# A change to a kernel

A Trainium2 kernel in raw Bass. Each change is traced through the code before it is run; then its result is given, and at the end why.

## The inputs

From the reference program:

~~~python
D_MODEL = 1024
BATCH = 1
SEQ = 128
DEPTH = 2
DEC_BATCH = 1
DEC_SEQ = 128
PAST_LEN = 128
GRID_W = 64
HEAD_DIM = 64
W_GROUP = D_MODEL // 4
H_GDN = W_GROUP // HEAD_DIM
H_RET = W_GROUP // HEAD_DIM
H_NAT = W_GROUP // HEAD_DIM
SC_WIDTH = W_GROUP
GDN_CONV = 3
SC_CONV = 3
CHUNK = 64
WIN_ROWS = 8
WIN_COLS = 16
QBLOCK = 128
ROPE_BASE = 10000.0
N_GROUPS = 4
EXPERTS_PER_GROUP = 8
N_EXPERTS = N_GROUPS * EXPERTS_PER_GROUP
TOP_K = 2
EXPERT_FF = 256
EPS = 1e-6
IN_SIZES = (3 * W_GROUP, W_GROUP, 2 * H_GDN, 2 * H_GDN, 3 * W_GROUP, W_GROUP, 3 * W_GROUP, 3 * SC_WIDTH)
IN_WIDTH = 3 * W_GROUP + W_GROUP + 4 * H_GDN + 4 * W_GROUP + 3 * W_GROUP + 3 * SC_WIDTH
kernel_name = 'hybrid_diffusion_parallel_heads_step'
~~~

The reference program's inputs, by name, type and shape:

~~~text
x_prompt: float32 [1, 128, 1024]
x_sample: float32 [1, 128, 1024]
state_gdn: float32 [1, 2, 2, 4, 64, 64]
state_ret: float32 [1, 2, 2, 4, 64, 64]
cache_nat_k: float32 [1, 2, 128, 4, 64]
cache_nat_v: float32 [1, 2, 128, 4, 64]
c: float32 [1, 1024]
c_ctx: float32 [1024]
ada_w: float32 [2, 1024, 6144]
ada_b: float32 [2, 6144]
norm_mix_w: float32 [2, 1024]
norm_ffn_w: float32 [2, 1024]
w_in: float32 [2, 1024, 3600]
gdn_conv_w: float32 [2, 3, 768]
gdn_a_log: float32 [2, 2, 4]
gdn_dt_bias: float32 [2, 2, 4]
gdn_norm_w: float32 [2, 64]
ret_gamma_logit: float32 [2, 2, 4]
nat_q_norm_w: float32 [2, 64]
nat_k_norm_w: float32 [2, 64]
nat_rpb: float32 [2, 4, 15, 31]
sc_conv_w: float32 [2, 3, 256]
w_out: float32 [2, 1024, 1024]
router_group_w: float32 [2, 1024, 4]
router_group_b: float32 [2, 4]
router_expert_w: float32 [2, 1024, 32]
router_expert_b: float32 [2, 32]
moe_w_gate: float32 [2, 32, 1024, 256]
moe_w_up: float32 [2, 32, 1024, 256]
moe_w_down: float32 [2, 32, 256, 1024]
~~~

## The kernel

This version passes the check below. Parts that the changes do not touch are left out, as marked.

~~~python
import math
from contextlib import ExitStack
import numpy as np
import concourse.bass as bass
from concourse import mybir
F32 = mybir.dt.float32
I32 = mybir.dt.int32
F32R = mybir.dt.float32r
ACT = mybir.ActivationFunctionType
ALU = mybir.AluOpType
AX = mybir.AxisListType
P = 128
D_MODEL, DEPTH = 1024, 2
KT = D_MODEL // P
NS = 2
TOK = NS * P
HEADS, HD = 4, 64
GRID_W, WIN_ROWS, WIN_COLS = 64, 8, 16
N_GROUPS, PER_GROUP, FF = 4, 8, 256
N_EXPERTS = N_GROUPS * PER_GROUP
QUAD, CAP = 4, 32
QUADS = N_EXPERTS // QUAD
PIECES = 4
PIECE_DMAS = (2, 2, 1, 1)
ROUTER = N_GROUPS + N_EXPERTS
EPS = 1e-6
BIG = 1e30
QK_SCALE = HD ** -0.5
LEVELS = 7
RING, SLOT = 4, 6144
ADA_SLOTS, IN_SLOTS, OUT_SLOTS = 8, 5, 3
HEAD_SLOTS = ADA_SLOTS + IN_SLOTS + OUT_SLOTS
ADA_TILES = 6
ADA_FIRST = 3
ADA_UNITS = ADA_TILES * KT
def ada_piece(s, level):
    own = ADA_FIRST + (2 if s == 0 else 4)
    if level < 0:
        return own, 0, 2 * ADA_UNITS // 3
    if level == 0:
        return own, 2 * ADA_UNITS // 3, ADA_UNITS // 3
    if s == 0:
        return ADA_FIRST + 3, (level - 1) * (ADA_UNITS // 6), ADA_UNITS // 6
    return None, 0, 0
def inverse_count(s, level, g, transposed, lowest):
    per_group = 4 * (LEVELS - 1 - lowest) + 2
    if level == LEVELS - 1:
        return s * per_group + per_group - 1 + g
    return s * per_group + 4 * (level - lowest) + 2 * g + 1 + transposed
def head_landed(l, n):
    j = n % RING
    return l * (16 * HEAD_SLOTS // RING + 16 * PIECE_DMAS[j] * QUADS) + 16 * (n // RING + 1)
def piece_landed(l, q, i):
    return l * (16 * HEAD_SLOTS // RING + 16 * PIECE_DMAS[i] * QUADS) + 16 * HEAD_SLOTS // RING + 16 * PIECE_DMAS[i] * (q + 1)
def ada_load(i):
    return i if i < ADA_FIRST else i + IN_SLOTS
def in_load(i):
    return ADA_FIRST + i
def out_load(i):
    return ADA_SLOTS + IN_SLOTS + i
TOKCOLS = 16 + 2 * HEADS * HD
OUT_TILES = (4, 2, 2)
assert HEAD_SLOTS % RING == 0 and PIECES == RING and QUAD * CAP == P and QUAD * SLOT == RING * SLOT
def layout(*parts):
    at, out = 0, {}
    for name, width in parts:
        out[name] = slice(at, at + width)
        at += width
    return out, at
CONST, CONST_W = layout(
    ("ident", P), ("zeros", P), ("ones", P), ("blockones", P), ("upto_f", P), ("upto_b", P),
    ("after_f", P), ("after_b", P), ("rot", P), ("cos", P), ("sin", P), ("lag_f", P), ("lag_b", P),
    ("cross_f", P), ("cross_b", P), ("colmask", GRID_W), ("fold", 2 * ADA_TILES), ("idx", 2), ("prio", PER_GROUP),
    ("levels", 2 * LEVELS * P))
PARAM, PARAM_W = layout(
# ... lines 76 to 79 left out
ARENA, ARENA_W = layout(
# ... lines 81 to 83 left out
GROUP_W = 8 * 512
PER = dict(
# ... lines 86 to 88 left out
    qk_sq=1, qk_mm=1, qk_rs=1, qk_dve=1, pad_act=1, pad_pool=1, gpad_act=1, gpad_pool=1, rope_mm=1, rope_dve=1, rpad_act=1, rpad_pool=1,
    p_hi=12, p_lo=12, zeroed=2, param_dma=16, layer_done=1,
    nat_mm=1, nat_max=1, nat_exp=1, nat_p=1, nat_tr=1, nat_pt=1, nat_o=1, nat_out=1,
    ret_exp=1, ret_mm=1, ret_a=1, ret_kt=1, ret_kd=1, ret_o=1, ret_sf=1, ret_st=1, ret_og=1,
    ret_mean=1, ret_sq=1, ret_var=1, ret_rs=1, ret_out=1,
    vnp_zero=1, gr_mm=8, gr_mask=4, gr_exp=4, gr_dec=4, gcol_mm=2, gcol_exp=2, vt_mm=2, vt_act=2,
    ks_mm=2, z_dve=2, inv_c=28, inv_dmm=28, inv_dev=24, inv_umm=44, inv_upd=52,
    vn_mm=4, vn_dve=4, qd_g=1, qd_mm=1, qd_exp=1, qd_dve=1, kd_dve=1, gs_mm=1, gs_st=1, go_mm=2, go_dve=2,
    gn_sq=1, gn_mm=1, gn_rs=1, gn_out=1,
    out_mm=3, res_dve=3, route_mm=1, route_exp1=1, route_d1=1, route_exp2=1, route_d2=1, route_dve=1,
    h_hi=1, h_lo=1, route_oh=1, ht_mm=4, ht_act=4, rank_mm=1, flag=1, sel=4, selw=4,
    ga_mm=16, ga_act=8, ga_dve=8, st_mm=8, st_act=8, silu=8, act_dve=8, tr_mm=8, act_t=8,
    d_mm=8, y_act=8, y_dve=8, sc_mm=8, piece_mm=32, y_mm=4,
)
def build_trunk(nc, src, dst):
    with ExitStack() as ctx:
        def sb(name, *shape):
            return ctx.enter_context(nc.sbuf_tensor(name, list(shape), F32))
        def two_types(name, *shape):
            with nc.sbuf_tensor(name, list(shape), F32) as plain:
                pass
            rounded = ctx.enter_context(nc.sbuf_tensor(name + "_r", list(shape), F32R))
            return plain, rounded
        with nc.sbuf_tensor("ring_all", [P, RING * SLOT], F32) as ring_all:
            pass
        ring, ring_r = zip(*(two_types(f"ring{j}", P, SLOT) for j in range(RING)))
        xT = sb("xT", P, KT, TOK)
        hT, hT_r = two_types("hT", P, KT, TOK)
# ... lines 117 to 143 left out
        most = ctx.enter_context(nc.sbuf_tensor("most", [P, 1], I32))
        ps = ctx.enter_context(nc.psum_tensor("ps", [P, 8, 512], F32))
        sem = {name: ctx.enter_context(nc.semaphore(name)) for name in PER}
        slot_in = [ctx.enter_context(nc.semaphore(f"slot_in{j}")) for j in range(RING)]
        const_in = ctx.enter_context(nc.semaphore("const_in"))
        cond_in = ctx.enter_context(nc.semaphore("cond_in"))
        cond_zero = ctx.enter_context(nc.semaphore("cond_zero"))
        cond_e = ctx.enter_context(nc.semaphore("cond_silu"))
        state_out = ctx.enter_context(nc.semaphore("state_out"))
        kv_out = ctx.enter_context(nc.semaphore("kv_out"))
        y_out = ctx.enter_context(nc.semaphore("y_out"))
        gen = {name: ctx.enter_context(nc.semaphore("gen_" + name))
               for name in ("go", "in", "gu", "silu", "act", "tr", "t")}
        chain_dve = ctx.enter_context(nc.semaphore("chain_dve"))
        chain_act = ctx.enter_context(nc.semaphore("chain_act"))
        def C(name):
            return const[:, CONST[name]]
        def Q(name):
            return param[:, PARAM[name]]
        def A(name):
            return arena[:, ARENA[name]]
        def bc(ap, *shape):
            return ap.broadcast_to([P, *shape])
# ... lines 167 to 183 left out
        def group(g, part):
            at = g0 + g * GROUP_W + part * 512
            return arena[:, at:at + 512].rearrange("p (h c) -> p h c", h=HEADS)
# ... lines 187 to 189 left out
        qdec = arena[:, tail + 1024:tail + 1536].rearrange("p (g j c) -> p g j c", g=2, j=2)
        assert tail + 1536 <= ARENA_W
        MOE, MOE_W = layout(
            ("norm2", 2048), ("ht", 2 * D_MODEL), ("sel", 2 * N_EXPERTS * CAP), ("selw", 2 * N_EXPERTS * CAP), ("xg", 2 * D_MODEL),
            ("sel_t", 2 * TOK), ("g_silu", FF), ("gat", FF), ("act_t", FF), ("ysb", D_MODEL),
            ("mask", 2 * N_EXPERTS), ("rank", 2 * N_EXPERTS), ("gen_t", 2 * TOK))
        assert MOE_W <= ARENA_W
        def M(name):
            return arena[:, MOE[name]]
        h_lo = hT_r[:]
        ph_hi, pw_hi = (arena_r[:, ARENA["gpad"]].rearrange("p (k t) -> p k t", k=KT),
                        [arena_r[:, at:at + 2048].rearrange("p (k n) -> p k n", k=KT) for at in (ARENA["norm"].start, ARENA["npad"].start)])
        ht = M("ht").rearrange("p (s n) -> p s n", s=2)
        sel, selw = (M(name).rearrange("p (s e c) -> p s e c", s=2, e=N_EXPERTS) for name in ("sel", "selw"))
        sel_cols, selw_cols = (M(name).rearrange("p (s n) -> p s n", s=2) for name in ("sel", "selw"))
        xg = M("xg").rearrange("p (b k c) -> p b k c", b=2, k=KT)
        sel_t = M("sel_t").rearrange("p (b t) -> p b t", b=2)
        g_silu, gat, act_t, ysb = M("g_silu"), M("gat"), M("act_t"), M("ysb")
        mask, rank = (M(name).rearrange("p (s e) -> p s e", s=2) for name in ("mask", "rank"))
        gen_t = M("gen_t").rearrange("p (k t) -> p k t", k=2)
        piece_at = (0, 8192, 16384, 20480)
        def up_gate(i, e, k):
            slot = ring_all[:, piece_at[i]:piece_at[i] + 8192].rearrange("p (e w k n) -> p e w k n", e=QUAD, w=2, k=4)
            return slot[:, e, :, k, :]
        def down_rows(kk, e, half):
            slot = ring_all[:, piece_at[2 + kk]:piece_at[2 + kk] + 4096].rearrange("p (e h n) -> p e h n", e=QUAD, h=2)
            return slot[:, e, half, :]
        norm2 = arena[:, 0:2048]
        nat_s = norm[:, 0:1536]
        nat_t = A("raw")[:, 0:1536]
        ef = arena[:, ARENA["sb"].start:ARENA["sb"].start + 512].rearrange("p (h c) -> p h c", h=HEADS)
        eb = arena[:, ARENA["sb"].start + 512:ARENA["sb"].start + 1024].rearrange("p (h c) -> p h c", h=HEADS)
        qx = arena[:, ARENA["ub"].start:ARENA["ub"].start + 512].rearrange("p (d j c) -> p d j c", d=2, j=2)
        ret_a = norm[:, 0:1024].rearrange("p (s h c) -> p s h c", s=2, h=HEADS)
        ret_kd = norm[:, 1024:1536].rearrange("p (d n) -> p d n", d=2)
        upto = [C("upto_f"), C("upto_b")]
        after = [C("after_f"), C("after_b")]
        s_gdn = Q("s_gdn").rearrange("p (d j c) -> p d j c", d=2, j=2)
        s_ret = Q("s_ret").rearrange("p (d j c) -> p d j c", d=2, j=2)
        ck = Q("ck").rearrange("p (h c) -> p h c", h=HEADS)
        cv = Q("cv").rearrange("p (h c) -> p h c", h=HEADS)
        def bank(b, width=512):
            return ps[:, b, 0:width]
        def heads(ap):
            return ap.rearrange("p (h c) -> p h c", h=HEADS)
        def unit_slot(v):
            return 1 + v // 3, slice(v % 3 * 2 * P, (v % 3 + 1) * 2 * P)
        def tiles768(ap, cols):
            return ap.rearrange("p (k n) -> p k n", k=KT)[:, :, cols]
        def proj_bank(u):
            return (u + 2) % 8
        block = ctx.enter_context(nc.Block())
        def rise(layer, name, n):
            return layer * PER[name] + n
        class Links:
            def __init__(self):
                self.count = 0
            def next(self):
                self.count += 1
                return self.count
            def restart(self):
                self.count = 0
        @block.sync
        def _(sp):
            sp.dma_start(condT, src["condT"]).then_inc(cond_in, 16)
            def ring_in(n, what):
                rows, width = what
                sp.dma_start(ring[n % RING][:, 0:width], rows).then_inc(slot_in[n % RING], 16)
            loads = [None] * HEAD_SLOTS
            for i in range(ADA_SLOTS):
                loads[ada_load(i)] = ("ada_w", i, SLOT, "ada_mm", i + 1)
            for i in range(IN_SLOTS):
                loads[in_load(i)] = ("w_feat", i - 1, SLOT, "proj_mm", 3 * i + 3)
            loads[in_load(0)] = ("w_tok", None, KT * TOKCOLS, "proj_mm", 3)
            for i in range(OUT_SLOTS):
                loads[out_load(i)] = ("w_out", sum(OUT_TILES[:i]) * KT * P, OUT_TILES[i] * KT * P, "out_mm", i + 1)
            def head_slot(l, i):
                name, part, width, _, _ = loads[i]
                if name == "w_tok":
                    return src[name][l], width
                if name == "w_out":
                    return src[name][l][:, part:part + width], width
                return src[name][l, part], width
            def slot_free(l, i):
                if i < HEAD_SLOTS:
                    _, _, _, name, n = loads[i]
                    sp.wait_ge(sem[name], rise(l, name, n))
                else:
                    sp.wait_ge(sem["piece_mm"], rise(l, "piece_mm", i - HEAD_SLOTS + 1))
            def piece_in(i, four):
                to = ring_all[:, piece_at[i]:piece_at[i] + (8192 if i < 2 else 4096)]
                if i < 2:
                    for w in range(2):
                        rows = four[:, :, w * 2048 + i * 1024:w * 2048 + (i + 1) * 1024].rearrange("e p r -> p e r")
                        sp.dma_start(to.rearrange("p (e w r) -> p e w r", e=QUAD, w=2)[:, :, w, :], rows).then_inc(slot_in[i], 16)
                else:
                    rows = four[:, :, 4096 + (i - 2) * D_MODEL:4096 + (i - 1) * D_MODEL].rearrange("e p r -> p e r")
                    sp.dma_start(to.rearrange("p (e r) -> p e r", e=QUAD), rows).then_inc(slot_in[i], 16)
            for l in range(DEPTH):
                for i in range(HEAD_SLOTS):
                    if i >= RING:
                        slot_free(l, i - RING)
                    elif l > 0:
                        last = max(p for p in range(PIECES) if piece_at[p] < (i + 1) * SLOT)
                        slot_free(l - 1, HEAD_SLOTS + N_EXPERTS - PIECES + last)
                    ring_in(i, head_slot(l, i))
                    if l == 0 and i == 0:
                        sp.dma_start(xT[:], src["xT"]).then_inc(const_in, 16)
                        sp.dma_start(const[:], src["const"]).then_inc(const_in, 16)
                    if i == RING - 1:
                        if l > 0:
                            sp.wait_ge(sem["layer_done"], l + 1)
                        sp.dma_start(param[:], src["param"][l]).then_inc(sem["param_dma"], 16)
                for i in range(PIECES):
                    for j in range(piece_at[i] // SLOT, (piece_at[i] + (8192 if i < 2 else 4096) - 1) // SLOT + 1):
                        slot_free(l, HEAD_SLOTS - RING + j)
                    piece_in(i, src["moe"][l, 0:QUAD])
                with sp.Fori(1, QUADS) as turn:
                    e4 = turn * QUAD
                    for i in range(PIECES):
                        sp.wait_ge(sem["piece_mm"], e4 + (l * PER["piece_mm"] + i - PIECES + 1))
                        piece_in(i, src["moe"][l, bass.ds(e4, QUAD)])
            sp.wait_ge(sem["layer_done"], DEPTH + 1)
            sp.dma_start(dst["yT"], xT[:]).then_inc(y_out, 16)
            sp.wait_ge(y_out, 16)
        @block.tensor
        def _(pe):
            mm = nc.tensor.matmul
            def in_slot(l, i):
                pe.wait_ge(slot_in[i % RING], head_landed(l, i))
            with pe.Fori(0, DEPTH) as l:
                pe.wait_ge(cond_e, 1)
                pe.wait_ge(sem["layer_done"], rise(l, "layer_done", 1))
                def ada(i, bank_in, units=range(ADA_UNITS)):
                    if units[0] == 0:
                        in_slot(l, ada_load(i))
                    slot = ring[ada_load(i) % RING][:]
                    for u in units:
                        m, k = divmod(u, KT)
                        lead = 2 * (ADA_TILES - 1 - m)
                        j = 32 * (k % 4)
                        last = mm(ps[j:j + 32, bank_in, 0:P], condp[:, k, lead:lead + 32], slot[:, k * 768 + m * P:k * 768 + (m + 1) * P],
                                  start=u < 4, stop=u >= ADA_UNITS - 4, tile_position=(0, j), skip_group_check=True)
                    if units[-1] == ADA_UNITS - 1:
                        last.then_inc(sem["ada_mm"], 1)
                def ada_transpose(i, bank_out):
                    pe.wait_ge(const_in, 32)
                    pe.wait_ge(sem["ada_row"], rise(l, "ada_row", i + 1))
                    mm(ps[:, bank_out, 0:2 * ADA_TILES], adarow[:], C("fold"),
                       start=True, stop=True).then_inc(sem["ada_tr"], 1)
                def norm_sum(squares, part, bank_in, tiles):
                    pe.wait_ge(sem["norm_sq"], rise(l, "norm_sq", part))
                    for k in tiles:
                        last = mm(bank(bank_in, TOK), C("ones"), squares[:, k * TOK:(k + 1) * TOK], start=k == 0, stop=k == KT - 1)
                    if tiles[-1] == KT - 1:
                        last.then_inc(sem["norm_mm"], 1)
# ... lines 346 to 465 left out
                def half_blocks(out, h, left, right):
                    for c in range(2):
                        part = slice(HD * c, HD * (c + 1))
                        last = mm(ps[part, out, h * P + HD * c:h * P + HD * (c + 1)], left[:, h, part], right[:, h, part],
                                  start=True, stop=True, tile_position=(0, HD * c), skip_group_check=True)
                    return last
# ... lines 472 to 631 left out
                mm(ps[:, 1, 64:96], C("ones"), mask[:, 1], start=False, stop=True).then_inc(sem["rank_mm"], 1)
                def piece_here(q, i):
                    pe.wait_ge(slot_in[i], piece_landed(l, q, i))
                def gather(q):
                    pe.wait_ge(sem["sel"], rise(l, "sel", q // 2 + 1))
                    for half in range(2):
                        for k in range(4):
                            for s in range(NS):
                                at = (4 * half + k) * P
                                last = mm(ps[:, 5 + half, k * P:(k + 1) * P], ht[:, s, at:at + P], sel_cols[:, s, q * P:(q + 1) * P],
                                          start=s == 0, stop=s == 1)
                        last.then_inc(sem["ga_mm"], 1)
                def weights_turned(q):
                    pe.wait_ge(sem["selw"], rise(l, "selw", q // 2 + 1))
                    if q > 0:
                        pe.wait_ge(sem["st_act"], rise(l, "st_act", q))
                    for s in range(NS):
                        last = nc.tensor.transpose(ps[:, 7, TOK + s * P:TOK + (s + 1) * P], selw_cols[:, s, q * P:(q + 1) * P], ident)
                    last.then_inc(sem["st_mm"], 1)
                def gate_up(q):
                    pe.wait_ge(sem["ga_act"], rise(l, "ga_act", q + 1))
                    pe.wait_ge(sem["ga_dve"], rise(l, "ga_dve", q + 1))
                    for i in range(2):
                        piece_here(q, i)
                        for k in range(4):
                            for e in range(QUAD):
                                rows = slice(CAP * e, CAP * (e + 1))
                                last = mm(ps[rows, 4, :].rearrange("p (w n) -> p w n", w=2), xg[:, q % 2, 4 * i + k, rows], up_gate(i, e, k),
                                          start=i + k == 0, stop=i == 1 and k == 3, tile_position=(0, CAP * e), skip_group_check=True)
                        last.then_inc(sem["piece_mm"], 1)
                def down(q):
                    for kk in range(2):
                        piece_here(q, 2 + kk)
                        for half in range(2):
                            for e in range(QUAD):
                                rows = slice(CAP * e, CAP * (e + 1))
                                last = mm(ps[rows, 5 + half, :], act_t[:, kk * P + CAP * e:kk * P + CAP * (e + 1)], down_rows(kk, e, half),
                                          start=kk == 0, stop=kk == 1, tile_position=(0, CAP * e), skip_group_check=True)
                            if kk == 1 and half == 0:
                                last.then_inc(sem["d_mm"], 1)
                        last.then_inc(sem["piece_mm"], 1)
                def scatter(q):
                    for f in range(KT):
                        if f == 0:
                            pe.wait_ge(sem["y_act"], rise(l, "y_act", q + 1))
                            pe.wait_ge(sem["st_act"], rise(l, "st_act", q + 1))
                        if f == 4:
                            pe.wait_ge(sem["y_dve"], rise(l, "y_dve", q + 1))
                        last = mm(ps[:, f // 2, (f % 2) * TOK:(f % 2 + 1) * TOK], ysb[:, f * P:(f + 1) * P], sel_t[:, q % 2, :],
                                  start=q == 0 and f % 2 == 0, stop=q == QUADS - 1, skip_group_check=True)
                        if q == QUADS - 1 and f % 2:
                            last.then_inc(sem["y_mm"], 1)
                    if q < QUADS - 1:
                        last.then_inc(sem["sc_mm"], 1)
                pe.wait_ge(const_in, 32)
                pe.wait_ge(sem["flag"], rise(l, "flag", 1))
                fullest = pe.value_load(most[0:1, 0:1], min_val=0, max_val=TOK)
                with pe.If(fullest < CAP + 1):
                    pe.wait_ge(sem["ht_act"], rise(l, "ht_act", 4))
                    gather(0)
                    weights_turned(0)
                    for q in range(QUADS):
                        gate_up(q)
                        if q < QUADS - 1:
                            gather(q + 1)
                            weights_turned(q + 1)
                        pe.wait_ge(sem["act_dve"], rise(l, "act_dve", q + 1))
                        pe.wait_ge(sem["st_act"], rise(l, "st_act", min(q + 2, QUADS)))
                        for kk in range(2):
                            last = nc.tensor.transpose(ps[:, 7, kk * P:(kk + 1) * P], gat[:, kk * P:(kk + 1) * P], ident)
                        last.then_inc(sem["tr_mm"], 1)
                        pe.wait_ge(sem["act_t"], rise(l, "act_t", q + 1))
                        if q < QUADS - 1:
                            pe.wait_ge(sem["ga_act"], rise(l, "ga_act", q + 2))
                            pe.wait_ge(sem["ga_dve"], rise(l, "ga_dve", q + 2))
                        down(q)
                        scatter(q)
                    pe.sem_inc(sem["sc_mm"], 1)
                with pe.Else():
                    pe.wait_ge(sem["ht_act"], rise(l, "ht_act", 4))
                    pe.wait_ge(sem["selw"], rise(l, "selw", 4))
                    for q in range(QUADS - 1):
                        for i in range(PIECES):
                            piece_here(q, i)
                            pe.sem_inc(sem["piece_mm"], 1)
                    for i in range(PIECES):
                        piece_here(QUADS - 1, i)
                    pe.sem_inc(gen["go"], 1)
                    for b in range(4):
                        mm(bank(b), C("zeros"), const[:, 0:512], start=True, stop=True, skip_group_check=True)
                    w_gu = ring[0][:, 0:4096].rearrange("p (w k n) -> p k w n", w=2, k=KT)
                    w_d = ring[0][:, 4096:6144].rearrange("p (k n) -> p k n", k=2)
                    with pe.Fori(0, N_EXPERTS) as e:
                        pe.wait_ge(gen["in"], 16)
                        pe.sem_clear(gen["in"])
                        for s in range(NS):
                            for k in range(KT):
                                last = mm(bank(4 + s).rearrange("p (w n) -> p w n", w=2), hT[:, k, s * P:(s + 1) * P], w_gu[:, k],
# ... lines 730 to 732 left out
                        for s in range(NS):
                            for kk in range(2):
                                last = nc.tensor.transpose(ps[:, 7, kk * TOK + s * P:kk * TOK + (s + 1) * P],
                                                           xg[:, s, kk, :], ident)
                        last.then_inc(gen["tr"], 1)
                        pe.wait_ge(gen["t"], e + 1)
                        for f in range(KT):
                            for kk in range(2):
                                last = mm(ps[:, f // 2, (f % 2) * TOK:(f % 2 + 1) * TOK], w_d[:, kk, f * P:(f + 1) * P], gen_t[:, kk, :],
                                          start=False, stop=True, skip_group_check=True)
                        last.then_inc(gen["go"], 1)
                    pe.wait_ge(gen["go"], N_EXPERTS + 1)
                    for name in gen:
                        pe.sem_clear(gen[name])
                    pe.sem_inc(sem["piece_mm"], PIECES)
# ... lines 748 to 750 left out
        def _(act):
# ... lines 752 to 756 left out
            with act.Fori(0, DEPTH) as l:
# ... lines 758 to 760 left out
                def square_sums():
                    at = 0
                    for i, tiles in enumerate(OUT_TILES):
                        act.wait_ge(sem["res_dve"], rise(l, "res_dve", i + 1))
                        go(norm2[:, at * TOK:(at + tiles) * TOK], xT[:, at:at + tiles, :].rearrange("p k t -> p (k t)"),
                           ACT.Square).then_inc(sem["norm_sq"], 1)
                        at += tiles
                def inverse_rms(n):
                    act.wait_ge(sem["norm_mm"], rise(l, "norm_mm", n))
                    go(rstd[:], bank(1 if n == 1 else 5, TOK), ACT.Ln, bias=EPS, scale=1.0 / D_MODEL).then_inc(chain_act, 1)
                    act.wait_ge(chain_act, links.next())
                    go(rstd[:], rstd[:], ACT.Exp, scale=-0.5).then_inc(sem["norm_rs"], 1)
                def modulate(n):
                    act.wait_ge(sem["h_scaled"], rise(l, "h_scaled", n + 1))
                    which, sh = (0, 0) if n == 1 else (1, 24)
                    for k in range(4):
                        for s in range(NS):
                            t = hT[:, k, s * P:(s + 1) * P]
                            last = go(t, t, ACT.Identity, bias=adaT[:, sh + k, s:s + 1], scale=scale1[:, which, k, s:s + 1])
                    last.then_inc(sem["h_act"], 1)
                def ada_rows(i, bank_in):
                    act.wait_ge(sem["ada_mm"], rise(l, "ada_mm", i + 1))
                    if i > 0:
                        act.wait_ge(sem["ada_tr"], rise(l, "ada_tr", i))
                    go(adarow[:], ps[:, bank_in, 0:P], ACT.Copy).then_inc(sem["ada_row"], 1)
# ... lines 786 to 793 left out
                def unit_high(v):
                    i, cols = unit_slot(v)
                    if v % 3 == 0:
                        n = in_load(i)
                        act.wait_ge(slot_in[n % RING], head_landed(l, n))
                    if v > 1:
                        act.wait_ge(sem["proj_mm"], rise(l, "proj_mm", v + 2))
                    go(pw_hi[v % 2], tiles768(ring[in_load(i) % RING][:], cols), ACT.Copy).then_inc(sem["p_hi"], 1)
                def copy_unit(u, out, how=ACT.Copy):
                    act.wait_ge(sem["proj_mm"], rise(l, "proj_mm", u + 1))
                    go(out, bank(proj_bank(u)), how).then_inc(sem["proj_act"], 1)
# ... lines 805 to 923 left out
                links.restart()
                def gathered(q):
                    act.wait_ge(sem["ga_mm"], rise(l, "ga_mm", 2 * q + 1))
                    go(xg[:, q % 2, 0:4, :].rearrange("p k c -> p (k c)"), bank(5), ACT.Copy).then_inc(sem["ga_act"], 1)
                    act.wait_ge(sem["st_mm"], rise(l, "st_mm", q + 1))
                    go(sel_t[:, q % 2, :], ps[:, 7, TOK:2 * TOK], ACT.Copy).then_inc(sem["st_act"], 1)
                act.wait_ge(const_in, 32)
                act.wait_ge(sem["flag"], rise(l, "flag", 1))
                fullest = act.value_load(most[0:1, 0:1], min_val=0, max_val=TOK)
                with act.If(fullest < CAP + 1):
                    gathered(0)
                    for q in range(QUADS):
                        act.wait_ge(sem["piece_mm"], rise(l, "piece_mm", PIECES * q + 2))
                        go(g_silu, bank(4, FF), ACT.Silu).then_inc(sem["silu"], 1)
                        if q < QUADS - 1:
                            gathered(q + 1)
                        act.wait_ge(sem["d_mm"], rise(l, "d_mm", q + 1))
                        if q > 0:
                            act.wait_ge(sem["sc_mm"], rise(l, "sc_mm", q))
                        go(ysb[:, 0:512], bank(5), ACT.Copy).then_inc(sem["y_act"], 1)
                with act.Else():
                    with act.Fori(0, N_EXPERTS) as e:
                        act.wait_ge(gen["go"], e + 1)
                        act.dma_start(ring[0][:], src["moe"].rearrange("l e p n -> (l e) p n")[bass.ds(l * N_EXPERTS + e, 1)].rearrange("o p n -> (o p) n"))\
                           .then_inc(gen["in"], 16)
                        for s in range(NS):
                            act.wait_ge(gen["gu"], e * 2 + (s + 1))
                            go(xg[:, s, 2:4, :].rearrange("p k c -> p (k c)"), bank(4 + s, FF), ACT.Silu).then_inc(gen["silu"], 1)
                    for name in ("ga_act", "st_act", "silu", "y_act"):
                        act.sem_inc(sem[name], PER[name])
        @block.vector
        def _(dve):
            V = nc.vector
            tt, ts, stt, copy = V.tensor_tensor, V.tensor_scalar, V.scalar_tensor_tensor, V.tensor_copy
            V.memset(natm[:], 0.0).then_inc(sem["layer_done"], 1)
            dve.wait_ge(const_in, 32)
            with dve.Fori(0, DEPTH) as l:
                links = Links()
                dve.wait_ge(sem["layer_done"], rise(l, "layer_done", 1))
# ... lines 963 to 966 left out
                def ada_columns(i, bank_out):
                    dve.wait_ge(sem["ada_tr"], rise(l, "ada_tr", i + 1))
                    m = slice(ADA_TILES * i, ADA_TILES * (i + 1))
                    tt(adaT[:, m, :], ps[:, bank_out, 0:2 * ADA_TILES].rearrange("p (m s) -> p m s", s=NS),
                       bc(Q("ada_b")[:, m].unsqueeze(2), ADA_TILES, NS), ALU.add).then_inc(sem["ada_dve"], 1)
                def norm_scale(n, at, name):
                    return stt(scale1[:, n], adaT[:, at:at + KT, :], 1.0, bc(Q(name).unsqueeze(2), KT, NS), ALU.add, ALU.mult)
# ... lines 974 to 1006 left out
                dve.wait_ge(chain_dve, links.next())
                stt(spa, spx, -1.0, spx, ALU.mult, ALU.max).then_inc(sem["sp_in"], 1)
                dve.wait_ge(sem["h_hi"], rise(l, "h_hi", 1))
                tt(h_lo, hT[:], ph_hi, ALU.subtract).then_inc(sem["h_lo"], 1)
                def unit_low(v):
                    dve.wait_ge(sem["p_hi"], rise(l, "p_hi", v + 1))
                    i, cols = unit_slot(v)
                    tt(tiles768(ring_r[in_load(i) % RING][:], cols), tiles768(ring[in_load(i) % RING][:], cols), pw_hi[v % 2],
                       ALU.subtract).then_inc(sem["p_lo"], 1)
                def conv_tap(tap, out, inp, taps, tiles):
                    for m in range(tiles):
                        k = taps[:, 3 * m + tap:3 * m + tap + 1]
                        t = inp[:, m, :, tap:tap + P]
                        o = out(m)
                        last = ts(o, t, k, None, ALU.mult) if tap == 0 else stt(o, t, k, o, ALU.mult, ALU.add)
                    return last
# ... lines 1023 to 1034 left out
                dve.wait_ge(sem["sp_act"], rise(l, "sp_act", 1))
                stt(spx, spx, 0.0, spe, ALU.max, ALU.add).then_inc(chain_dve, 1)
                dve.wait_ge(chain_dve, links.next())
                stt(gdec[:], spx[:, 0:16].rearrange("p (s n) -> p s n", s=2), -1.0, bc(nega[:].unsqueeze(1), 2, 8), ALU.mult, ALU.mult)
# ... lines 1039 to 1085 left out
                dve.wait_ge(chain_dve, links.next())
                V.tensor_reduce(natm[:], nat_s.rearrange("p (n k) -> p n k", k=P), AX.X, ALU.max).then_inc(chain_dve, 1)
                dve.wait_ge(chain_dve, links.next())
                tt(natm[:, 4:8], natm[:, 4:8], natm[:, 8:12], ALU.max).then_inc(chain_dve, 1)
                dve.wait_ge(chain_dve, links.next())
                ts(natm[:, 0:8], natm[:, 0:8], -1.0, None, ALU.mult).then_inc(sem["nat_max"], 1)
# ... lines 1092 to 1121 left out
                def states(out, first):
                    for i in range(2):
                        lo = slice(64 * i, 64 * i + 64)
                        last = copy(out[lo], ps[lo, first:first + 2, :].rearrange("p d (j n) -> p d j n", j=2)[:, :, :, 192 * i:192 * i + HD])
                    return last
# ... lines 1127 to 1217 left out
                def residual(gate, tiles):
                    for f in tiles:
                        for s in range(NS):
                            t = xT[:, f, s * P:(s + 1) * P]
                            last = stt(t, ps[:, f // 2, (f % 2) * TOK + s * P:(f % 2) * TOK + (s + 1) * P],
                                       adaT[:, gate + f, s:s + 1], t, ALU.mult, ALU.add)
                    return last
# ... lines 1225 to 1239 left out
                dve.wait_ge(chain_dve, links.next())
                V.tensor_reduce(gm, rt[:, :, 0:4], AX.X, ALU.max).then_inc(chain_dve, 1)
                dve.wait_ge(chain_dve, links.next())
                tt(gd, rt[:, :, 0:4], bc(gm.unsqueeze(2), 2, 4), ALU.subtract).then_inc(chain_dve, 1)
                dve.wait_ge(chain_dve, links.next())
                stt(tmp4, gd, 0.0, bc(prio4.unsqueeze(1), 2, 4), ALU.is_ge, ALU.mult).then_inc(sem["route_d1"], 1)
                dve.wait_ge(sem["route_d1"], rise(l, "route_d1", 1))
                V.tensor_reduce(pick, tmp4, AX.X, ALU.max).then_inc(chain_dve, 1)
                dve.wait_ge(chain_dve, links.next())
                tt(oh4, tmp4, bc(pick.unsqueeze(2), 2, 4), ALU.is_equal).then_inc(chain_dve, 1)
# ... lines 1250 to 1256 left out
                for n, (m, oh) in enumerate(((m1, oh1), (m2, oh2))):
                    V.tensor_reduce(m, els, AX.X, ALU.max).then_inc(chain_dve, 1)
                    dve.wait_ge(chain_dve, links.next())
                    for s in range(NS):
                        last = stt(tmp8[:, s], els[:, s], m[:, s:s + 1], prio8, ALU.is_equal, ALU.mult)
                    last.then_inc(chain_dve, 1)
                    dve.wait_ge(chain_dve, links.next())
                    V.tensor_reduce(pick, tmp8, AX.X, ALU.max).then_inc(chain_dve, 1)
                    dve.wait_ge(chain_dve, links.next())
                    tt(oh, tmp8, bc(pick.unsqueeze(2), 2, PER_GROUP), ALU.is_equal).then_inc(chain_dve, 1)
                    dve.wait_ge(chain_dve, links.next())
                    if n == 0:
                        stt(els, oh1, -BIG, els, ALU.mult, ALU.add).then_inc(chain_dve, 1)
                        dve.wait_ge(chain_dve, links.next())
                tt(e2, m2, m1, ALU.subtract).then_inc(sem["route_d2"], 1)
                tt(c8, oh1, oh2, ALU.add).then_inc(chain_dve, 1)
                dve.wait_ge(chain_dve, links.next())
# ... lines 1274 to 1280 left out
                dve.wait_ge(sem["route_exp2"], rise(l, "route_exp2", 1))
                ts(tw, e2, 1.0, None, ALU.add).then_inc(chain_dve, 1)
                dve.wait_ge(chain_dve, links.next())
                V.reciprocal(tw, tw).then_inc(chain_dve, 1)
                dve.wait_ge(chain_dve, links.next())
                tt(tw, tw, gw, ALU.mult).then_inc(chain_dve, 1)
                dve.wait_ge(chain_dve, links.next())
                tt(e2, e2, tw, ALU.mult).then_inc(chain_dve, 1)
                dve.wait_ge(chain_dve, links.next())
                tt(oh1, oh1, bc(tw.unsqueeze(2), 2, PER_GROUP), ALU.mult)
                tt(oh2, oh2, bc(e2.unsqueeze(2), 2, PER_GROUP), ALU.mult).then_inc(chain_dve, 1)
                dve.wait_ge(chain_dve, links.next())
                tt(c8, oh1, oh2, ALU.add).then_inc(chain_dve, 1)
# ... lines 1294 to 1302 left out
                for g in range(N_GROUPS):
# ... lines 1304 to 1306 left out
                    tt(sel[:, :, eight, :], bc(C("cross_f")[:, 0:CAP].unsqueeze(1).unsqueeze(1), 2, PER_GROUP, CAP),
                       bc(rank[:, :, eight].unsqueeze(3), 2, PER_GROUP, CAP), ALU.is_equal).then_inc(sem["sel"], 1)
                def gathered(q):
                    dve.wait_ge(sem["ga_mm"], rise(l, "ga_mm", 2 * q + 2))
                    copy(xg[:, q % 2, 4:8, :].rearrange("p k c -> p (k c)"), bank(6)).then_inc(sem["ga_dve"], 1)
                fullest = dve.value_load(most[0:1, 0:1], min_val=0, max_val=TOK)
                with dve.If(fullest < CAP + 1):
                    gathered(0)
                    for q in range(QUADS):
# ... lines 1316 to 1320 left out
                        copy(act_t, bank(7, FF)).then_inc(sem["act_t"], 1)
                        dve.wait_ge(sem["piece_mm"], rise(l, "piece_mm", PIECES * (q + 1)))
                        if q > 0:
                            dve.wait_ge(sem["sc_mm"], rise(l, "sc_mm", q))
                        copy(ysb[:, 512:1024], bank(6)).then_inc(sem["y_dve"], 1)
                with dve.Else():
                    with dve.Fori(0, N_EXPERTS) as e:
                        for s in range(NS):
                            dve.wait_ge(gen["silu"], e * 2 + (s + 1))
                            stt(xg[:, s, 0:2, :].rearrange("p k c -> p (k c)"), ps[:, 4 + s, FF:2 * FF], comb_flat[:, bass.ds(e + s * N_EXPERTS, 1)],
                                xg[:, s, 2:4, :].rearrange("p k c -> p (k c)"), ALU.mult, ALU.mult).then_inc(gen["act"], 1)
                        dve.wait_ge(gen["tr"], e + 1)
                        copy(gen_t.rearrange("p k t -> p (k t)"), bank(7)).then_inc(gen["t"], 1)
                    for name in ("ga_dve", "act_dve", "act_t", "y_dve"):
                        dve.sem_inc(sem[name], PER[name])
                for f in range(0, KT, 2):
                    dve.wait_ge(sem["y_mm"], rise(l, "y_mm", f // 2 + 1))
                    last = residual(40, range(f, f + 2))
                last.then_inc(sem["layer_done"], 1)
        @block.gpsimd
        def _(pool):
            G = nc.gpsimd
# ... lines 1343 to 1412 left out
def constants():
# ... lines 1414 to 1416 left out
    def put(name, a):
        c[:, CONST[name]] = a
# ... lines 1419 to 1426 left out
    half = HD // 4
# ... lines 1428 to 1440 left out
    put("colmask", np.tile(np.where(inside, 0.0, -BIG), (P // GRID_W, 1)))
# ... lines 1442 to 1451 left out
def kernel(x_prompt, x_sample, state_gdn, state_ret, cache_nat_k, cache_nat_v, c, c_ctx,
# ... lines 1453 to 1458 left out
    A = np.asarray
    def feat(a):
        a = A(a)
        return np.swapaxes(a.reshape(*a.shape[:-1], -1, P), -1, -2)
    def rows(a):
        a = A(a)
        return np.moveaxis(a.reshape(*a.shape[:-2], -1, P, a.shape[-1]), -3, -2)
# ... lines 1466 to 1482 left out
    moe = np.concatenate([rows(moe_w_gate).reshape(DEPTH, N_EXPERTS, P, -1), rows(moe_w_up).reshape(DEPTH, N_EXPERTS, P, -1),
                          rows(moe_w_down).reshape(DEPTH, N_EXPERTS, P, -1)], -1)
    par = np.zeros((DEPTH, P, PARAM_W), np.float32)
    def put(name, a):
        par[:, :, PARAM[name]] = a
    def everywhere(a):
        return np.broadcast_to(A(a).reshape(DEPTH, 1, -1), (DEPTH, P, A(a)[0].size))
    def pair(a):
        return np.concatenate([A(a), A(a)], 1)[:, :, None]
    put("norm_mix", feat(norm_mix_w))
# ... lines 1493 to 1529 left out
    src = {n: nc.dram_tensor(f"in_{n}", list(a.shape), F32, kind="ExternalInput").ap() for n, a in arrays.items()}
    outs = dict(yT=(P, KT, TOK), nkT=(DEPTH, P, 2, P), nv=(DEPTH, P, 2, 2, HD), s_ret=(DEPTH, P, 4 * HD), s_gdn=(DEPTH, P, 4 * HD))
    dst = {n: nc.dram_tensor(f"out_{n}", list(shape), F32, kind="ExternalOutput").ap() for n, shape in outs.items()}
# ... lines 1533 to 1535 left out
    def state(a):
        return np.asarray(a).reshape(DEPTH, 2, HD, 2, 2, HD).transpose(0, 3, 4, 1, 2, 5).reshape(1, DEPTH, 2, HEADS, HD, HD)
# ... lines 1538 to 1542 left out
~~~

## The check

Each version is built for the chip and then run in the instruction-level simulator with its race detector on. The run must end, and the outputs must be finite and agree with the reference within bounds. A version can fail by a data race, a semaphore race, a deadlock, NaN or inf, wrong values, a read of memory that it has not written, or a refusal by the build. The simulator fills memory that was never written with NaN and refuses most reads of bytes that still belong to an earlier tile. The race detector takes semaphore waits and drains, with what follows from them, as order. Queue order serves between TensorE's matmuls and transposes, except in the row-tile case below; on another engine it does not order a compute instruction's write after an earlier compute instruction's read, whatever the distance. It also counts as data races, when nothing orders them, two engines on one PSUM bank and 32-partition quadrant, reads included; two matmuls from different row tiles of one tiling mode into one bank and quadrant; and two Pool instructions in which different Q7 cores both read or both write the same 16 partitions, the cores being counted from each operand's start partition. A wait on an engine's compute instruction covers its earlier compute instructions. Most reads of SBUF or PSUM bytes last written under another tensor's name are refused, padding included.

## Change 1, to the kernel above

~~~diff
--- before.py
+++ after.py
@@ -20,8 +20,9 @@
 N_EXPERTS = N_GROUPS * PER_GROUP
 QUAD, CAP = 4, 32
 QUADS = N_EXPERTS // QUAD
-PIECES = 4
-PIECE_DMAS = (2, 2, 1, 1)
+GATE_UP, DOWN, DOWN_LAST = 0, 1, 2
+PIECES = 2
+PIECE_DMAS = (2, 1)
 ROUTER = N_GROUPS + N_EXPERTS
 EPS = 1e-6
 BIG = 1e30
@@ -47,11 +48,14 @@
     if level == LEVELS - 1:
         return s * per_group + per_group - 1 + g
     return s * per_group + 4 * (level - lowest) + 2 * g + 1 + transposed
+def slot_base(l, j):
+    pieces = PIECE_DMAS[j] * QUADS if j < PIECES else int(j == DOWN_LAST)
+    return l * (16 * HEAD_SLOTS // RING + 16 * pieces)
 def head_landed(l, n):
-    j = n % RING
-    return l * (16 * HEAD_SLOTS // RING + 16 * PIECE_DMAS[j] * QUADS) + 16 * (n // RING + 1)
+    return slot_base(l, n % RING) + 16 * (n // RING + 1)
 def piece_landed(l, q, i):
-    return l * (16 * HEAD_SLOTS // RING + 16 * PIECE_DMAS[i] * QUADS) + 16 * HEAD_SLOTS // RING + 16 * PIECE_DMAS[i] * (q + 1)
+    turns = 1 if i == DOWN_LAST else PIECE_DMAS[i] * (q + 1)
+    return slot_base(l, i) + 16 * HEAD_SLOTS // RING + 16 * turns
 def ada_load(i):
     return i if i < ADA_FIRST else i + IN_SLOTS
 def in_load(i):
@@ -60,7 +64,7 @@
     return ADA_SLOTS + IN_SLOTS + i
 TOKCOLS = 16 + 2 * HEADS * HD
 OUT_TILES = (4, 2, 2)
-assert HEAD_SLOTS % RING == 0 and PIECES == RING and QUAD * CAP == P and QUAD * SLOT == RING * SLOT
+assert HEAD_SLOTS % RING == 0 and QUAD * CAP == P and QUAD * SLOT == RING * SLOT
 def layout(*parts):
     at, out = 0, {}
     for name, width in parts:
@@ -98,7 +102,7 @@
     out_mm=3, res_dve=3, route_mm=1, route_exp1=1, route_d1=1, route_exp2=1, route_d2=1, route_dve=1,
     h_hi=1, h_lo=1, route_oh=1, ht_mm=4, ht_act=4, rank_mm=1, flag=1, sel=4, selw=4,
     ga_mm=16, ga_act=8, ga_dve=8, st_mm=8, st_act=8, silu=8, act_dve=8, tr_mm=8, act_t=8,
-    d_mm=8, y_act=8, y_dve=8, sc_mm=8, piece_mm=32, y_mm=4,
+    d_mm=8, y_act=8, y_dve=8, sc_mm=8, piece_mm=PIECES * QUADS, y_mm=4,
 )
 def build_trunk(nc, src, dst):
     with ExitStack() as ctx:
@@ -207,13 +211,13 @@
         g_silu, gat, act_t, ysb = M("g_silu"), M("gat"), M("act_t"), M("ysb")
         mask, rank = (M(name).rearrange("p (s e) -> p s e", s=2) for name in ("mask", "rank"))
         gen_t = M("gen_t").rearrange("p (k t) -> p k t", k=2)
-        piece_at = (0, 8192, 16384, 20480)
-        def up_gate(i, e, k):
-            slot = ring_all[:, piece_at[i]:piece_at[i] + 8192].rearrange("p (e w k n) -> p e w k n", e=QUAD, w=2, k=4)
+        piece_at, piece_end = (0, QUAD * 4096), (QUAD * 4096, QUAD * SLOT)
+        def up_gate(e, k):
+            slot = ring_all[:, piece_at[GATE_UP]:piece_end[GATE_UP]].rearrange("p (e w k n) -> p e w k n", e=QUAD, w=2, k=KT)
             return slot[:, e, :, k, :]
         def down_rows(kk, e, half):
-            slot = ring_all[:, piece_at[2 + kk]:piece_at[2 + kk] + 4096].rearrange("p (e h n) -> p e h n", e=QUAD, h=2)
-            return slot[:, e, half, :]
+            slot = ring_all[:, piece_at[DOWN]:piece_end[DOWN]].rearrange("p (e k h n) -> p e k h n", e=QUAD, k=2, h=2)
+            return slot[:, e, kk, half, :]
         norm2 = arena[:, 0:2048]
         nat_s = norm[:, 0:1536]
         nat_t = A("raw")[:, 0:1536]
@@ -276,22 +280,23 @@
                     sp.wait_ge(sem[name], rise(l, name, n))
                 else:
                     sp.wait_ge(sem["piece_mm"], rise(l, "piece_mm", i - HEAD_SLOTS + 1))
-            def piece_in(i, four):
-                to = ring_all[:, piece_at[i]:piece_at[i] + (8192 if i < 2 else 4096)]
-                if i < 2:
-                    for w in range(2):
-                        rows = four[:, :, w * 2048 + i * 1024:w * 2048 + (i + 1) * 1024].rearrange("e p r -> p e r")
-                        sp.dma_start(to.rearrange("p (e w r) -> p e w r", e=QUAD, w=2)[:, :, w, :], rows).then_inc(slot_in[i], 16)
-                else:
-                    rows = four[:, :, 4096 + (i - 2) * D_MODEL:4096 + (i - 1) * D_MODEL].rearrange("e p r -> p e r")
-                    sp.dma_start(to.rearrange("p (e r) -> p e r", e=QUAD), rows).then_inc(slot_in[i], 16)
+            gate_up_to = ring_all[:, piece_at[GATE_UP]:piece_end[GATE_UP]].rearrange("p (e r) -> p e r", e=QUAD)
+            down_to = ring_all[:, piece_at[DOWN]:piece_end[DOWN]].rearrange("p (e r) -> p e r", e=QUAD)
+            def gate_up_in(four, pair):
+                e2 = slice(2 * pair, 2 * pair + 2)
+                sp.dma_start(gate_up_to[:, e2, :], four[e2, :, 0:4096].rearrange("e p r -> p e r")).then_inc(slot_in[GATE_UP], 16)
+            def down_in(four):
+                sp.dma_start(down_to, four[:, :, 4096:SLOT].rearrange("e p r -> p e r")).then_inc(slot_in[DOWN], 16)
+            def down_half_in(four, kk, piece):
+                half = slice(kk * D_MODEL, (kk + 1) * D_MODEL)
+                sp.dma_start(down_to[:, :, half], four[:, :, 4096:SLOT][:, :, half].rearrange("e p r -> p e r")).then_inc(slot_in[piece], 16)
             for l in range(DEPTH):
                 for i in range(HEAD_SLOTS):
                     if i >= RING:
                         slot_free(l, i - RING)
                     elif l > 0:
                         last = max(p for p in range(PIECES) if piece_at[p] < (i + 1) * SLOT)
-                        slot_free(l - 1, HEAD_SLOTS + N_EXPERTS - PIECES + last)
+                        slot_free(l - 1, HEAD_SLOTS + (QUADS - 1) * PIECES + last)
                     ring_in(i, head_slot(l, i))
                     if l == 0 and i == 0:
                         sp.dma_start(xT[:], src["xT"]).then_inc(const_in, 16)
@@ -300,15 +305,25 @@
                         if l > 0:
                             sp.wait_ge(sem["layer_done"], l + 1)
                         sp.dma_start(param[:], src["param"][l]).then_inc(sem["param_dma"], 16)
-                for i in range(PIECES):
-                    for j in range(piece_at[i] // SLOT, (piece_at[i] + (8192 if i < 2 else 4096) - 1) // SLOT + 1):
-                        slot_free(l, HEAD_SLOTS - RING + j)
-                    piece_in(i, src["moe"][l, 0:QUAD])
-                with sp.Fori(1, QUADS) as turn:
-                    e4 = turn * QUAD
-                    for i in range(PIECES):
-                        sp.wait_ge(sem["piece_mm"], e4 + (l * PER["piece_mm"] + i - PIECES + 1))
-                        piece_in(i, src["moe"][l, bass.ds(e4, QUAD)])
+                four = src["moe"][l, 0:QUAD]
+                slot_free(l, HEAD_SLOTS - RING)
+                slot_free(l, HEAD_SLOTS - RING + 1)
+                gate_up_in(four, 0)
+                slot_free(l, HEAD_SLOTS - RING + 2)
+                gate_up_in(four, 1)
+                slot_free(l, HEAD_SLOTS - RING + 3)
+                down_in(four)
+                for q in range(1, QUADS):
+                    four = src["moe"][l, q * QUAD:(q + 1) * QUAD]
+                    sp.wait_ge(sem["piece_mm"], rise(l, "piece_mm", PIECES * (q - 1) + 1))
+                    gate_up_in(four, 0)
+                    gate_up_in(four, 1)
+                    sp.wait_ge(sem["piece_mm"], rise(l, "piece_mm", PIECES * q))
+                    if q < QUADS - 1:
+                        down_in(four)
+                    else:
+                        down_half_in(four, 0, DOWN)
+                        down_half_in(four, 1, DOWN_LAST)
             sp.wait_ge(sem["layer_done"], DEPTH + 1)
             sp.dma_start(dst["yT"], xT[:]).then_inc(y_out, 16)
             sp.wait_ge(y_out, 16)
@@ -651,17 +666,19 @@
                 def gate_up(q):
                     pe.wait_ge(sem["ga_act"], rise(l, "ga_act", q + 1))
                     pe.wait_ge(sem["ga_dve"], rise(l, "ga_dve", q + 1))
-                    for i in range(2):
-                        piece_here(q, i)
-                        for k in range(4):
-                            for e in range(QUAD):
-                                rows = slice(CAP * e, CAP * (e + 1))
-                                last = mm(ps[rows, 4, :].rearrange("p (w n) -> p w n", w=2), xg[:, q % 2, 4 * i + k, rows], up_gate(i, e, k),
-                                          start=i + k == 0, stop=i == 1 and k == 3, tile_position=(0, CAP * e), skip_group_check=True)
-                        last.then_inc(sem["piece_mm"], 1)
+                    piece_here(q, GATE_UP)
+                    for k in range(KT):
+                        for e in range(QUAD):
+                            rows = slice(CAP * e, CAP * (e + 1))
+                            last = mm(ps[rows, 4, :].rearrange("p (w n) -> p w n", w=2), xg[:, q % 2, k, rows], up_gate(e, k),
+                                      start=k == 0, stop=k == KT - 1, tile_position=(0, CAP * e), skip_group_check=True)
+                    last.then_inc(sem["piece_mm"], 1)
                 def down(q):
                     for kk in range(2):
-                        piece_here(q, 2 + kk)
+                        if kk == 0:
+                            piece_here(q, DOWN)
+                        elif q == QUADS - 1:
+                            piece_here(q, DOWN_LAST)
                         for half in range(2):
                             for e in range(QUAD):
                                 rows = slice(CAP * e, CAP * (e + 1))
@@ -669,7 +686,7 @@
                                           start=kk == 0, stop=kk == 1, tile_position=(0, CAP * e), skip_group_check=True)
                             if kk == 1 and half == 0:
                                 last.then_inc(sem["d_mm"], 1)
-                        last.then_inc(sem["piece_mm"], 1)
+                    last.then_inc(sem["piece_mm"], 1)
                 def scatter(q):
                     for f in range(KT):
                         if f == 0:
@@ -714,7 +731,7 @@
                         for i in range(PIECES):
                             piece_here(q, i)
                             pe.sem_inc(sem["piece_mm"], 1)
-                    for i in range(PIECES):
+                    for i in (GATE_UP, DOWN, DOWN_LAST):
                         piece_here(QUADS - 1, i)
                     pe.sem_inc(gen["go"], 1)
                     for b in range(4):
@@ -933,7 +950,7 @@
                 with act.If(fullest < CAP + 1):
                     gathered(0)
                     for q in range(QUADS):
-                        act.wait_ge(sem["piece_mm"], rise(l, "piece_mm", PIECES * q + 2))
+                        act.wait_ge(sem["piece_mm"], rise(l, "piece_mm", PIECES * q + 1))
                         go(g_silu, bank(4, FF), ACT.Silu).then_inc(sem["silu"], 1)
                         if q < QUADS - 1:
                             gathered(q + 1)
~~~

### Trace

1. The diff by hunk.
   - Constants: `PIECES = 2`, `PIECE_DMAS = (2, 1)`, and names `GATE_UP, DOWN, DOWN_LAST = 0, 1, 2`.
   - `slot_base`, `head_landed`, `piece_landed`: thresholds on `slot_in[0..3]`.
   - The assert drops `PIECES == RING`.
   - `PER["piece_mm"]` goes from 32 to 16.
   - `piece_at`/`piece_end`, `up_gate`, `down_rows`: views of `ring_all`.
   - Sync block: new DMA helpers, a new wait for the next layer's first four head loads, and the `Fori` over quads unrolled.
   - PE: `gate_up` has one `piece_here` wait and one `piece_mm` rise; `down` has one or two `piece_here` waits and one `piece_mm` rise; the Else list of pieces changes.
   - ACT: the wait before Silu becomes `PIECES * q + 1`.

2. Shapes and bytes. `piece_at = (0, 16384)` and `piece_end = (16384, 24576)`; the ring is 4 × 6144 = 24576 wide. `up_gate` splits 16384 as 4 × 2 × 8 × 256, so `slot[:, e, :, k, :]` is [128, 2, 256]. Expert e starts at 4096e, gate in the first 2048 and up in the next, which matches the `moe` concatenation. `down_rows` splits 8192 as 4 × 2 × 2 × 512; each expert's source row has kk at 1024 steps and half at 512. `gate_up_in` writes [128, 2, 4096] from an equal source, and `down_half_in` writes [128, 4, 1024]. Sizes agree, and no operand leaves SBUF or DRAM.

3. Head totals. `HEAD_SLOTS` is 16, so each `slot_in` gets 64 per layer from heads. Pieces add 16·2·8 = 256 on slot 0. Slot 1 gets 16·1·8 = 128: seven whole down loads plus the first half of the eighth. Slot 2 gets 16 from `DOWN_LAST`, slot 3 none. `slot_base` gives 320, 192, 80 and 64 per layer, equal to what is issued. In layer 0, `piece_landed(0, 7, DOWN)` is 64 + 128 = 192, and `piece_landed(0, 7, DOWN_LAST)` is 80. The counts close.

4. Does a quad's load overwrite bytes still being read? PE raises `piece_mm` to 2q+1 at the end of `gate_up(q)` and to 2q+2 at the end of `down(q)`. For q=1, sync waits 1 before gate/up and 2 before down; for q=4, 7 and 8; for q=7, 13 and 14. Each wait is the last reader of the region being refilled. First trip: pair 0 covers 0–8191, in slots 0 and 1, after loads 12 and 13 are released; pair 1 covers 8192–16383, after 14; down after 15. This closes.

5. Consumers of `piece_mm`. ACT waits 2q+1, the end of `gate_up(q)`, before reading bank 4. DVE's `PIECES * (q + 1)` is 2q+2, the end of `down(q)`, before copying bank 6. ACT's bank 5 read waits `d_mm`, still raised at kk 1, half 0. The start and stop flags keep one start per row tile per group: `k == 0` through `k == KT - 1`. No bank is newly shared.

6. Else branch. Seven quads raise 2 each, 14 in all; the three final waits cover slots 0, 1 and 2, and the final `pe.sem_inc(sem["piece_mm"], PIECES)` brings 16. Sync needs at most 14 to issue quad 7, so nothing sticks there.

7. Layer boundary, bytes. For l=1 the wait uses `last = max(p for p in range(PIECES) if piece_at[p] < (i + 1) * SLOT)`. For i=0 the bound is 6144, giving 0; i=1, 12288, giving 0; i=2, 18432, giving 1; i=3, 24576, giving 1. `slot_free(0, 16 + 14 + last)` then waits `piece_mm` 15, 15, 16, 16. Loads 0 and 1 write 0–12287, last read by `gate_up(7)`, which value 15 ends. Loads 2 and 3 write from 12288 on, after 16. The bytes are safe.

8. Layer boundary, semaphores. Could a head load raise a `slot_in` on which PE is still waiting for an older piece?
   - Load 0 raises `slot_in[0]` after value 15; `gate_up(7)` waited for all of slot 0's 320 before that. Closed.
   - Load 2 raises `slot_in[2]` after 16; `down(7)` had already waited 80. Closed.
   - Load 3 raises `slot_in[3]`, which no piece uses. Closed.
   - Load 1 raises `slot_in[1]` after value 15 only. The pending wait on that semaphore is `piece_here(q, DOWN)` in `down(7)`, for 192, and `down(7)` comes after `gate_up(7)`.

9. Following load 1 through. Sync, at q=7, waits 13 and issues both gate/up pairs, waits 14 and issues `down_half_in(four, 0, DOWN)`, which takes `slot_in[1]` from 176 to 192, then the `DOWN_LAST` half. It enters l=1, waits 15 for load 0, waits 15 again for load 1, and issues `ring_in(1, ...)` with `.then_inc(slot_in[1], 16)`, from 192 to 208. PE reaches 15 with waits on `slot_in[0]`, `ga_act` and `ga_dve` for quad 7; none concerns `slot_in[1]`. So the down half may still be in flight when load 1 starts.

10. Does a queue rule order the two? The Trainium skill's page on DMA says completion is not FIFO per issuing engine, that each engine taking part posts its own increment, and that two DMAs in flight sharing one semaphore can let an early wait pass. The wait for 192 can therefore be met partly by load 1's increments, with some of the down half not landed. The `layer_done` wait comes only after load 3 is issued, too late. Before the change load 1 waited for piece 1's matmuls, and piece 1 was the user of `slot_in[1]`, so the same line protected both bytes and count. Now the semaphore's user, `DOWN`, lies in other ring columns, and the byte test no longer protects the count.

11. Is the shared count on slot 0 the same fault? Two gate/up DMAs are in flight on `slot_in[0]`, but PE waits for the full sum of both, and nothing later is issued on it before `gate_up(q)` ends. That closes.

12. Weighing. Shapes, totals and byte reuse hold. The open place is `slot_in[1]` at the turn from layer 0 to layer 1: the wait for 192 in `down(7)` has two unordered sources. It exists whenever the capacity branch runs in layer 0; the Else branch waits for all three pieces before its last rise and would hide it. The routing values are not printed, but 32 places against an average of 16 tokens per expert make the capacity branch likely. The forecast is a semaphore race on `slot_in[1]`; stale down weights would be only its consequence.

Verdict before the run: it fails with a semaphore race (chance of passing: 8 in 100).

### Result

The version failed with a semaphore race.

~~~text
SemaphoreRace: PE (I-3289) waits for semaphore $222 slot_in1 >= 192, which can be met by SP (I-125) (incremented it to 192) and also by SP (I-130) (incremented it to 208): on hardware the wait may pass after either.
~~~

## Trying a fix

Steps 8 to 10 found this. PE I-3289 is the wait for `slot_in1 >= 192` in `down(7)`; SP I-125 is likely the first down half and I-130 load 1 of layer 1. Load 1 must wait for `piece_mm` 16, covering the semaphore's user as well as the bytes.

~~~diff
--- before.py
+++ after.py
@@ -296,5 +296,5 @@
                         slot_free(l, i - RING)
                     elif l > 0:
-                        last = max(p for p in range(PIECES) if piece_at[p] < (i + 1) * SLOT)
+                        last = max(p for p in range(PIECES) if p == i or piece_at[p] < (i + 1) * SLOT)
                         slot_free(l - 1, HEAD_SLOTS + (QUADS - 1) * PIECES + last)
                     ring_in(i, head_slot(l, i))
~~~

The four head loads of layer 1 now wait for `piece_mm` 15, 16, 16, 16. PE raises 16 after its waits for 192 and 80, so load 1's increment comes after both. Both down halves are issued before that wait, so no deadlock cycle arises, and no total changes. The remaining risk is a second fault hidden by this one, perhaps at a left-out line; the recount of slots 0, 2 and 3 found none. Chance of passing: 92 in 100.

The patched version passed the check.

The pass confirms that load 1's increment is now ordered after PE's wait in `down(7)`; it says nothing of a chip, where the patched version was not run. The patch cures the fault, but load 1 can no longer overlap `down(7)`, though its bytes are free at 15. "Load 1 must wait for `piece_mm` 16" is too strong: landing the down rows on `slot_in[3]`, "which no piece uses", would be another place, with the counts in `slot_base` and `piece_landed` moved along.

## Why change 1 failed

The deciding rule is in the message and in the Trainium skill's DMA page: with two DMAs in flight on one semaphore, increments of the later can satisfy the wait for the earlier. Before the change, load 1's wait for piece 1's matmuls protected both the bytes and the count, since piece 1 used `slot_in[1]`. By that page a chip could be harmed: PE could read down weights that have not landed (not run).

The trace in hindsight. Steps 8 to 10 decided it: they separated the bytes of load 1 from its semaphore. Recounted, the layer totals 320, 192, 80 and 64 and the release values 15, 15, 16, 16 agree with the failing code. Step 5 has one false wording: it speaks of row tiles, but `tile_position=(0, CAP * e)` gives column tiles, each with one start per group; its conclusion stands.

The first result settles what step 12 left as likely: the Else branch raises `piece_mm` only to 14 before its last waits, so the capacity branch ran in layer 0. Step 11's reading of `slot_in[0]` holds: the patched version passes with both gate/up loads still on it.

To carry over. When a change pairs a buffer region with a different arrival semaphore, check that the next DMA raising that semaphore is ordered after the consumer's wait on it, or after the increments that this wait counts, apart from whether the bytes it overwrites are free.
